# A change to a kernel

A Trainium2 kernel in raw Bass. Each change is traced through the code before it is run; then its result is given, and at the end why.

## The inputs

From the reference program:

~~~python
D_MODEL = 1024
BATCH = 1
SEQ = 1024
DEPTH = 1
DEC_BATCH = 8
DEC_SEQ = 8
PAST_LEN = 4096
PAGE_SIZE = 128
MIX_W = D_MODEL
POOL_W = MIX_W // 2
POOL_WINDOWS = (2, 4, 8, 16)
N_POOL_GROUPS = len(POOL_WINDOWS)
POOL_GROUP_W = POOL_W // N_POOL_GROUPS
POOL_HIST = max(POOL_WINDOWS) - 1
N_HEADS = 8
V_DIM = (MIX_W - POOL_W) // N_HEADS
NOPE_DIM = 64
ROPE_DIM = 32
Q_LORA = D_MODEL // 4
KV_LORA = D_MODEL // 4
IN_W = POOL_W + Q_LORA + KV_LORA + ROPE_DIM
D_FF = 4 * D_MODEL
N_MOD = 6
ROPE_BASE = 10000.0
EPS = 1e-6
Q_BLOCK = 128
SOFTMAX_SCALE = 1.0 / math.sqrt(NOPE_DIM + ROPE_DIM)
NEG_INF = -1e30
kernel_name = "hymba_pool_mla_adaln_decode_step"
_drawn_inputs = setup_inputs
def setup_inputs(seed: int = 0) -> dict:
    key = jax.random.key(seed)
    ks = jax.random.split(key, 32)
    f32 = jnp.float32
    n_pages = PAST_LEN // PAGE_SIZE
    n_used = DEC_BATCH * n_pages
    n_phys = n_used + n_used // 4
    nrm = lambda k, shape, s: jax.random.normal(k, shape, f32) * s
    page_table = jax.random.permutation(ks[0], n_phys)[:n_used].reshape(DEC_BATCH, n_pages).astype(jnp.int32)
    return {
        "x_prompt": nrm(ks[1], (BATCH, SEQ, D_MODEL), 1.0),
        "x_sample": nrm(ks[2], (DEC_BATCH, DEC_SEQ, D_MODEL), 1.0),
        "cache_latent": nrm(ks[3], (DEPTH, n_phys, PAGE_SIZE, KV_LORA), 1.0),
        "cache_krope": nrm(ks[4], (DEPTH, n_phys, PAGE_SIZE, ROPE_DIM), 1.0),
        "state_pool": nrm(ks[5], (DEPTH, DEC_BATCH, POOL_HIST, POOL_W), 1.0),
        "page_table": page_table,
        "c_prompt": nrm(ks[6], (BATCH, D_MODEL), 1.0),
        "c_sample": nrm(ks[7], (DEC_BATCH, D_MODEL), 1.0),
        "w_mod": nrm(ks[8], (DEPTH, D_MODEL, N_MOD * D_MODEL), 0.5 * D_MODEL ** -0.5),
        "b_mod": nrm(ks[9], (DEPTH, N_MOD * D_MODEL), 0.02),
        "g_mix": 1.0 + nrm(ks[10], (DEPTH, D_MODEL), 0.05),
        "w_in": nrm(ks[11], (DEPTH, D_MODEL, IN_W), D_MODEL ** -0.5),
        "g_q": 1.0 + nrm(ks[12], (DEPTH, Q_LORA), 0.05),
        "w_uq": nrm(ks[13], (DEPTH, Q_LORA, N_HEADS, NOPE_DIM + ROPE_DIM), Q_LORA ** -0.5),
        "g_kv": 1.0 + nrm(ks[14], (DEPTH, KV_LORA), 0.05),
        "w_uk": nrm(ks[15], (DEPTH, KV_LORA, N_HEADS, NOPE_DIM), KV_LORA ** -0.5),
        "w_uv": nrm(ks[16], (DEPTH, KV_LORA, N_HEADS, V_DIM), KV_LORA ** -0.5),
        "w_pool": nrm(ks[17], (DEPTH, N_POOL_GROUPS, POOL_GROUP_W, POOL_GROUP_W), POOL_GROUP_W ** -0.5),
        "pool_scale": 1.0 + nrm(ks[18], (DEPTH, POOL_W), 0.1),
        "w_out": nrm(ks[19], (DEPTH, MIX_W, D_MODEL), MIX_W ** -0.5),
        "g_mlp": 1.0 + nrm(ks[20], (DEPTH, D_MODEL), 0.05),
        "w_up": nrm(ks[21], (DEPTH, D_MODEL, D_FF), D_MODEL ** -0.5),
        "w_down": nrm(ks[22], (DEPTH, D_FF, D_MODEL), D_FF ** -0.5),
        "g_final": 1.0 + nrm(ks[23], (D_MODEL,), 0.05),
    }
def setup_inputs(seed=0):
    import zlib
    import numpy as np
    out = dict(_drawn_inputs(seed))
    spreads = {}
    factors = {'cache_latent': 8.0,
     'cache_krope': 8.0,
     'g_q': 8.0,
     'w_uk': 2.96,
     'pool_scale': 3.03,
     'g_mlp': 2.741}
    for name, (base, spread) in spreads.items():
        noise = np.random.default_rng([zlib.crc32(name.encode()), seed]).standard_normal(out[name].shape)
        drawn = base * np.exp(spread * noise) if base else spread * noise
        out[name] = __import__('jax').numpy.asarray(drawn.astype(out[name].dtype))
    for name, factor in factors.items():
        out[name] = (out[name] * factor).astype(out[name].dtype)
    return out
~~~

## The kernel

This version passes the check below. Parts that the changes do not touch are left out, as marked.

~~~python
from contextlib import ExitStack
import concourse.bass as bass
from concourse import mybir
F32 = mybir.dt.float32
F32R = mybir.dt.float32r
I32 = mybir.dt.int32
U32 = mybir.dt.uint32
ALU = mybir.AluOpType
ACT = mybir.ActivationFunctionType
AX_X = mybir.AxisListType.X
RMAX = bass.bass_isa.ReduceOp.max
P = 128
D = 1024
KD = D // P
TP = 1024
PT = TP // P
NB, NS = 8, 8
TS = NB * NS
T = TP + TS
TT = PT + 1
H = 8
DN, DR, DV = 64, 32, 64
DQ = DN + DR
C = 256
CC = C // P
POOL = 512
NG = 4
# ... lines 28 to 30 left out
FF = 4096
FG = 4
# ... lines 33 to 37 left out
BLOCKS = ((0, 384), (384, 384), (768, 320))
PL = TP - BLOCKS[2][0]
NV = 76
V_MIX, V_MLP, V_FIN, V_POOL = 48, 56, 64, 72
# ... lines 42 to 45 left out
M_SH1, M_SC1, M_G1, M_SH2, M_SC2, M_G2 = (KD * j for j in range(6))
MLP_JOBS = [("up", 0), ("up", 1), ("down", 0), ("down", 1), ("up", 2), ("down", 2), ("up", 3), ("down", 3)]
def tile_rows(t):
    return P if t < PT else TS
class Chain:
    def __init__(self, eng, sem, settle=None):
        self.eng, self.sem, self.n, self.loop, self.settle = eng, sem, 0, None, settle
# ... lines 53 to 58 left out
    def enter(self, i, per):
        self.loop, self.start = (i, per), self.n
    def leave(self, times):
        per = self.n - self.start
        assert per == self.loop[1], f"chain raises {per} in the loop, not {self.loop[1]}"
        self.n, self.loop = self.start + per * times, None
def build(nc, x_p, x_s, cache_lat, cache_kr, state, table, c_p, c_s, w_mod, b_mod, g_mix, w_in, g_q, w_uq,
# ... lines 66 to 70 left out
    def sem(name):
        if name not in sems:
            sems[name] = ctx.enter_context(nc.semaphore(name))
        return sems[name]
    def arrive(eng):
        eng.drain().then_inc(sem("stage_done"), 1)
    def barrier(eng, k):
        arrive(eng)
        eng.wait_ge(sem("stage_done"), 5 * k)
# ... lines 80 to 82 left out
    R0 = H0 + 2 * KD * T * 4
    END = 229368
    def at(name, shape, dt, offset):
        n = 4
        for s in shape[1:]:
            n *= s
        assert offset + n <= END, (name, offset + n - END)
        return nc.alloc_sbuf_tensor_at(name, list(shape), dt, offset=offset)
# ... lines 91 to 102 left out
    ones = sm("ones", [P, P])
    modT = sm("modT", [P, 48, 10])
    vecT = sm("vecT", [P, NV])
    A1 = sm("A1", [P, KD, 9])
    A2_at = small[0]
    A2 = sm("A2", [P, KD, 9])
    siluT = sm("siluT", [P, KD, 9])
    eps = sm("eps", [P, 1])
# ... lines 111 to 121 left out
    xT = at("xT", [P, KD, T], F32, X0)
    hhi = at("hhi", [P, KD, T], F32R, H0)
    hlo = at("hlo", [P, KD, T], F32R, H0 + KD * T * 4)
    d_hi, d_lo = hhi[:, KD // 2:, :], hlo[:, KD // 2:, :]
    xstage = at("xstage", [P, 4, D], F32, R0)
# ... lines 127 to 134 left out
    sqb = at("sqb", [P, 2, KD, 384], F32, R0 + 61440)
    rrb = at("rrb", [P, 3, 384], F32, R0 + 86016)
# ... lines 137 to 211 left out
    sn_lo = at("sn_lo", [NS, 64], F32, X0 + 34496)
# ... lines 213 to 216 left out
    lr_lo = at("lr_lo", [P, 3, 512], F32R, R0 + 79872)
    kr_hi = at("kr_hi", [P, 512], F32R, R0 + 86016)
# ... lines 219 to 226 stand in the diff
    wr_lo = at("wr_lo", [P, 2, KD * P], F32R, R0 + 75776)
    wraw = at("wraw", [P, 2, KD * P], F32, R0 + 83968)
# ... lines 229 to 316 stand in the diff
        return mm
    def mod_turn(pe, row, out):
# ... lines 319 to 324 left out
    def _(sp):
# ... lines 326 to 334 left out
                sp.dma_start(ptab[q:q + 4 * PAGES - 3:4, :], table.rearrange("b g -> g b")).then_inc(sem("table_in"), 16)
        for t in range(TT):
            if t >= 4:
                sp.wait_ge(sem("tile_turned"), 2 * (t - 3))
            src = x_p[t * P:t * P + P, :] if t < PT else x_s
            sp.dma_start(xstage[:tile_rows(t), t % 4, :], src).then_inc(sem(f"x_in{t % 4}"), 16)
        w_in3 = w_in.rearrange("(k p) n -> p k n", p=P)
        def load_raw(j):
            if j >= 2:
                sp.wait_ge(sem("split"), j - 1)
            if j < 4:
                dst, src = raw[:, j % 2, :].rearrange("p (k n) -> p k n", k=2), w_in3[:, 2 * j:2 * j + 2, POOL:]
            elif j < 8:
                dst = raw[:, j % 2, 0:KD * P].rearrange("p (k n) -> p k n", k=KD)
                src = w_in3[:, :, (j - 4) * P:(j - 3) * P]
            elif j == 8:
                dst, src = raw[:, 0, 0:CC * H * DV].rearrange("p (k n) -> p k n", k=CC), w_uv.rearrange("(k p) n -> p k n", p=P)
            else:
                dst, src = raw[:, 1, 0:NG * P].rearrange("p (g n) -> p g n", g=NG), w_pool.rearrange("g i o -> i g o")
            sp.dma_start(dst, src).then_inc(sem(f"raw_in{j % 2}"), 16)
# ... lines 355 to 358 left out
        sp.wait_ge(sem("left"), TT)
        sp.wait_ge(sem("right"), TT)
        sp.dma_start(x_scr, xT[:, :, :].rearrange("p k t -> p (k t)")).then_inc(sem("x_kept"), 16)
# ... lines 362 to 364 left out
        barrier(sp, 1)
# ... lines 366 to 372 left out
        sp.dma_start(pool_s[:, 0:HIST - NS, :], state[:, NS:HIST, :]).then_inc(sem("stored"), 16)
        sp.wait_ge(sem("latents"), TT)
        sp.dma_start(lat_p.rearrange("(t p) c -> p t c", p=P), lat[:, 0:PT, :]).then_inc(sem("lat_out"), 16)
# ... lines 376 to 380 left out
        for b in range(NB):
            sp.dma_start(pool_s[b, HIST - NS:HIST, :], hist_s[b * NS:b * NS + NS, :]).then_inc(sem("stored"), 16)
        for t in range(TT):
            sp.wait_ge(sem("q_rotated"), t + 1)
            sp.dma_start(q_scr[t, :tile_rows(t), :], qst[:tile_rows(t), t % 2, :]).then_inc(sem(f"tile_out{t % 2}"), 16)
        sp.wait_ge(sem("tile_out0"), 16 * 5)
        sp.wait_ge(sem("tile_out1"), 16 * 4)
        sp.wait_ge(sem("lat_out"), 64)
        sp.wait_ge(sem("stored"), 16 * (2 + NB))
        barrier(sp, 2)
# ... lines 391 to 402 left out
        barrier(sp, 3)
        sp.dma_start(qs[:, :], q_scr[PT, 0:TS, :]).then_inc(sem("s4_in"), 16)
        sp.dma_start(wuk_all[:, :, :], w_uk.rearrange("(k p) n -> p k n", p=P)).then_inc(sem("s4_in"), 16)
        barrier(sp, 4)
        with sp.Fori(0, NB // 2) as i:
            for u in range(2):
                sp.wait_ge(sem("pv5"), 4 * (2 * i + u) + 4)
# ... lines 410 to 424 stand in the diff
                sp.wait_ge(sem("w_split"), 8 * i + j + 1)
                if kind == "up":
                    sp.dma_start(wraw[:, j % 2, :].rearrange("p (k n) -> p k n", k=KD),
# ... lines 428 to 439 stand in the diff
    def _(g):
        def settle():
            g.sem_inc(sem("settled"), 1)
        chain = Chain(g, sem("pool_chain"), settle)
        def split(hi, lo, src):
            chain(g.tensor_scalar(hi, src, 1.0, 0.0, ALU.mult, ALU.add))
            return g.tensor_tensor(lo, src, hi.bitcast(F32), ALU.subtract)
# ... lines 447 to 451 left out
        def split_raw(j):
            g.wait_ge(sem(f"raw_in{j % 2}"), 16 * (j // 2 + 1))
            if j < 4:
                src = raw[:, j % 2, :].rearrange("p (k n) -> p k n", k=2)
                hi, lo = wv_hi[:, 2 * j:2 * j + 2, :], wv_lo[:, 2 * j:2 * j + 2, :]
            elif j < 9:
# ... lines 458 to 460 left out
                src, hi, lo = raw[:, j % 2, 0:n], wg_hi[:, j % 2, 0:n], wg_lo[:, j % 2, 0:n]
            else:
                g.wait_ge(sem("u_mm"), 12)
                src, hi, lo = raw[:, 1, 0:NG * P], wg_hi[:, 1, 0:NG * P], wg_lo[:, 1, 0:NG * P]
            split(hi, lo, src).then_inc(sem("split"), 1)
        g.wait_ge(sem("tile_turned"), 2 * TT)
# ... lines 467 to 469 left out
        barrier(g, 1)
# ... lines 471 to 494 left out
        def split_v(hh, slot, q):
# ... lines 496 to 498 left out
            src = v_all[:, 2 * q:2 * q + 2, bass.ds(hh * DV, DV)]
# ... lines 500 to 534 left out
        def gather(b, u):
# ... lines 536 to 538 left out
            g.indirect_dma_start(pkr[:, u, :, :].rearrange("p r c -> p (r c)"), None, kr_rows,
                                 bass.IndirectOffsetOnAxis(idx_c[:, u, 4:5], 0)).then_inc(sem(f"pkr_in{u}"), 16)
            for j in range(4):
# ... lines 542 to 544 left out
                g.indirect_dma_start(page[:, u, 8 * j:8 * j + 8, :].rearrange("p r c -> p (r c)"), None, lat_rows,
                                     bass.IndirectOffsetOnAxis(idx_c[:, u, j:j + 1], 0)).then_inc(sem(f"page_in{u}{j}"), 16)
# ... lines 547 to 560 left out
        barrier(g, 5)
        g.sem_inc(sem("wo_split"), 2)
        with g.Fori(0, KD // 2) as i:
            chain.enter(i, 2)
            for u in range(2):
                g.wait_ge(sem(f"wo_in{u}"), 16 * i + 16)
                g.wait_ge(sem("wo_mm"), 2 * i + u + 1)
# ... lines 568 to 574 stand in the diff
            for j, (kind, f) in enumerate(MLP_JOBS):
                g.wait_ge(sem(f"w_in{j % 2}"), 64 * i + 16 * (j // 2 + 1))
                if kind == "up":
                    g.wait_ge(sem("up_mm"), 4 * i + f + 1)
                    hi, lo = wr_hi[:, f % 2, :], wr_lo[:, f % 2, :]
                else:
                    if f == 0:
                        g.wait_ge(sem("down_mm"), 8 * i + 1)
                    hi, lo = wd_hi[:, f, :], wd_lo[:, f, :]
# ... lines 584 to 590 stand in the diff
        pe.wait_ge(sem("vec_in"), 16 * 5)
# ... lines 592 to 596 left out
        def modulations(n):
# ... lines 598 to 600 left out
            if n >= 2:
                pe.wait_ge(sem("mod_ev"), n - 1)
            mod_matmuls(pe, wmod[:, n % 2, :, :], bank(4 + n % 2)).then_inc(sem("mod_mm"), 1)
        def mods_turned(n):
            pe.wait_ge(sem("mod_row"), n + 1)
            mod_turn(pe, modrow[:, n % 2, :], bank(4 + n % 2)).then_inc(sem("mod_turned"), 1)
        for t in range(TT):
            n = tile_rows(t)
            pe.wait_ge(sem(f"x_in{t % 4}"), 16 * (t // 4 + 1))
            if t >= 2:
                pe.wait_ge(sem("left"), t - 1)
                pe.wait_ge(sem("right"), t - 1)
            for half in range(2):
                for c in range(4):
                    f = 4 * half + c
                    mm = pe.transpose(bank(2 * (t % 2) + half)[:, c * P:c * P + n],
                                      xstage[:n, t % 4, f * P:f * P + P], ident[:n, :n])
                mm.then_inc(sem("tile_turned"), 1)
            if t in (3, 5):
# ... lines 620 to 626 stand in the diff
        mods_turned(3)
        arrive(pe)
        pe.wait_ge(sem("hist_in"), 16)
        pe.wait_ge(sem("n_root"), 2)
# ... lines 631 to 634 left out
        for t in range(TT):
# ... lines 636 to 638 left out
            if t % 3 == 0:
                pe.wait_ge(sem("h_ready"), t // 3 + 1)
# ... lines 641 to 649 left out
        for m in range(NG):
            pe.wait_ge(sem("split"), 5 + m)
            if m == 1:
                pe.wait_ge(sem("hist_ev"), 1)
                pe.wait_ge(sem("latents"), TT)
# ... lines 655 to 769 left out
        def values(hh, u, w):
# ... lines 771 to 774 left out
            for j in range(4 * w + 4):
                c0 = max(0, j - 4 * w) * P
# ... lines 777 to 780 left out
        def heads(i, last):
            for u in range(2):
# ... lines 783 to 788 left out
                pe.wait_ge(sem("mod_ev"), hh + 4)
                group = 0
                for t in range(PT):
# ... lines 792 to 797 left out
                    if t == 7 and not (last and u):
                        turn_q(hh + 1)
                    group = turn(hh, t, group)
                    if t == 4:
                        values(hh, u, 0)
# ... lines 803 to 808 stand in the diff
        make_k(0)
        with pe.Fori(0, H // 2 - 1) as i:
            heads(i, False)
        heads(H // 2 - 1, True)
        barrier(pe, 3)
# ... lines 814 to 831 left out
        barrier(pe, 4)
        pe.sem_inc(sem("pv5"), 8)
        pe.sem_inc(sem("s_done"), 1)
        pe.sem_inc(sem("s5_mm"), 3)
        def turn_unit(b, u, turns, unit):
# ... lines 837 to 840 left out
            for k in range(4):
                if kind == "rope":
                    r = 16 * n + 4 * k
                    src = pkr[:, u, r:r + 4, :].rearrange("p r c -> p (r c)")
                else:
                    src = page[:, u, 2 * n + k // 2, (k % 2) * P:(k % 2) * P + P]
# ... lines 847 to 886 left out
            pe.sem_inc(sem("settled"), 1)
# ... lines 888 to 917 left out
        barrier(pe, 5)
# ... lines 919 to 924 left out
        mm.then_inc(sem("at_mm"), 1)
        pe.wait_ge(sem("at_lo"), 1)
        def gemm(wh, wl, x_hi, x_lo, banks, chunks):
            for c in range(chunks):
                for q, (w, x) in enumerate(products(wh(c), wl(c), x_hi, x_lo)):
                    for b, (c0, N) in blocks():
                        mm = pe.matmul(bank(banks + b)[:, :N], w, x[:, c, c0:c0 + N],
                                       start=(c == 0 and q == 0), stop=(c == chunks - 1 and q == 2))
            return mm
        pe.sem_inc(sem("wo_mm"), 2)
        with pe.Fori(0, KD // 2) as i:
            for u in range(2):
                pe.wait_ge(sem("wo_split"), 2 * i + u + 3)
# ... lines 938 to 976 stand in the diff
            for half in range(2):
                for c in range(4):
# ... lines 979 to 984 stand in the diff
        act.wait_ge(sem("c_copied"), 1)
        act.activation(cE[:, :, :], cT[:, :, :], ACT.Exp, scale=-1.0).then_inc(sem("c_exp"), 1)
        def mod_row(n):
# ... lines 988 to 990 left out
            act.activation(modrow[:, n % 2, :], bank(4 + n % 2)[0:9, :], ACT.Copy).then_inc(sem("mod_row"), 1)
        def mod_rows():
            mod_row(2)
            mod_row(3)
        for t in range(TT):
            n = tile_rows(t)
            act.wait_ge(sem("tile_turned"), 2 * t + 1)
            act.activation(xT[:, 0:4, t * P:t * P + n],
                           bank(2 * (t % 2)).rearrange("p (k n) -> p k n", k=4)[:, :, 0:n], ACT.Copy)\
               .then_inc(sem("left"), 1)
            if t in (3, 5):
                mod_row(t // 2 - 1)
        act.wait_ge(sem("cst_ready"), 1)
# ... lines 1004 to 1010 stand in the diff
                       bank(7)[:, 0:NG * NB * HIST].rearrange("p (g b t) -> p g b t", g=NG, b=NB), ACT.Copy)\
           .then_inc(sem("hist_ev"), 1)
        for t in range(TT):
            n = tile_rows(t)
            act.wait_ge(sem("tok_mm"), t + 1)
            for half in range(2):
                chain(act.activation(junk[:n, :], bank(2 * (t % 2) + half)[:n, 0:C], ACT.Square,
# ... lines 1018 to 1032 left out
        for t in range(TT):
# ... lines 1034 to 1040 left out
            act.activation(kr_dst, bank(5 + t % 2)[0:DR, 0:n], ACT.Copy).then_inc(sem("turned_hi"), 1)
# ... lines 1042 to 1063 left out
        for g in range(NG):
            act.wait_ge(sem("pool_mm"), g + 1)
            for b, (c0, N) in blocks():
                act.activation(hhi[:, g, c0:c0 + N], bank(U_BANKS[g % 2][b])[:, 0:N], ACT.Copy,
                               scale=vecT[:, V_POOL + g:V_POOL + g + 1]).then_inc(sem("pool_hi"), 1)
# ... lines 1069 to 1095 left out
        def heads(i, last):
            for u in range(2):
                hh = 2 * i + u
                group = 0
                for t in range(PT):
# ... lines 1101 to 1105 left out
                    if t >= 1:
                        group = turned_hi(hh, t - 1, group)
# ... lines 1108 to 1148 left out
        def unit_hi(b, unit):
            kind, n = UNITS[unit]
            act.wait_ge(sem("t_mm"), 18 * b + unit + 1)
            if kind == "rope":
                act.wait_ge(sem("s5_mm"), 16 * b + 8 * n + 3)
                dst = kr_hi[:, :]
            else:
                act.wait_ge(sem("s5_mm"), 16 * b + max(n + 1, 3))
                dst = lr_hi[:, n % 3, :]
# ... lines 1158 to 1164 left out
        def exponentials(b, u, k):
            r0, r1 = EXP_PARTS[k]
            act.wait_ge(sem("sub5"), 3 * b + k + 1)
            act.activation(s_sb[u][:, r0:r1, :], s_sb[u][:, r0:r1, :], ACT.Exp, scale=SCALE).then_inc(sem("exp5"), 1)
        def phase(b, u, a, w):
# ... lines 1170 to 1183 left out
            act.activation(sn_lo[:, :], bank(5)[0:NS, 64:128], ACT.Copy).then_inc(sem("sn_lo_done"), 1)
        phase(-1, 1, True, False)
        with act.Fori(0, NB // 2 - 1) as i:
            phase(2 * i, 0, True, True)
            phase(2 * i + 1, 1, True, True)
        phase(NB - 2, 0, True, True)
# ... lines 1190 to 1200 stand in the diff
                    act.wait_ge(sem("up_mm"), 4 * i + f + 3)
                    act.wait_ge(sem("g_sq"), 12 * i + k + 1)
# ... lines 1203 to 1216 stand in the diff
        tt = v.tensor_tensor
        v.wait_ge(sem("consts"), 16)
# ... lines 1219 to 1221 left out
        v.tensor_copy(mask_new[:, :], cst[0:NS, K_NEW:K_NEW + 64])
        v.memset(eps[:, :], EPS)
        v.memset(ones[:, :], 1.0).then_inc(sem("cst_ready"), 1)
# ... lines 1225 to 1234 left out
        tt(siluT[:, :, :], cT[:, :, :], cE[:, :, :], ALU.mult).then_inc(sem("silu"), 1)
# ... lines 1236 to 1239 left out
        def mod_in(n):
            v.wait_ge(sem("mod_turned"), n + 1)
            modulate(4 * n, bank(4 + n % 2)).then_inc(sem("mod_ev"), 1)
        for t in range(TT):
            n = tile_rows(t)
            v.wait_ge(sem("tile_turned"), 2 * t + 2)
            v.tensor_copy(xT[:, 4:8, t * P:t * P + n],
                          bank(2 * (t % 2) + 1).rearrange("p (k n) -> p k n", k=4)[:, :, 0:n]).then_inc(sem("right"), 1)
            if t in (4, 6):
                mod_in(t // 2 - 2)
# ... lines 1250 to 1261 stand in the diff
            h = DR // 2
            tt(t1, x, cos.to_broadcast(shape) if shape else cos, ALU.mult)
            tt(t2[..., 0:h], x[..., h:], sin[..., 0:h].to_broadcast(shape[:-1] + [h]) if shape else sin[..., 0:h], ALU.mult)
            chain(tt(t2[..., h:], x[..., 0:h], sin[..., h:].to_broadcast(shape[:-1] + [h]) if shape else sin[..., h:],
                     ALU.mult))
            return tt(out, t1, t2, ALU.add)
        for t in range(TT):
# ... lines 1269 to 1271 left out
            left, right = bank(2 * (t % 2)), bank(2 * (t % 2) + 1)
# ... lines 1273 to 1278 left out
        def pool_raw(g):
            v.wait_ge(sem("u_ev"), g + 1)
            src, src_s = ue_p[:, g, :], ue_s[:, g, :, :]
# ... lines 1282 to 1382 left out
        def heads(i, last):
            for u in range(2):
                hh = 2 * i + u
                group = 0
                for t in range(PT):
# ... lines 1388 to 1394 left out
                    if t >= 2:
                        group = turned_lo(hh, t - 2, group)
# ... lines 1397 to 1399 left out
                group = turned_lo(hh, PT - 2, group)
# ... lines 1401 to 1408 left out
                    .then_inc(sem("mod_ev"), 1)
# ... lines 1410 to 1505 left out
        barrier(v, 5)
        v.wait_ge(sem("at_hi"), 1)
        tt(hlo[:, 4:8, TP:T], bank(6)[:, 0:4 * TS].rearrange("p (k n) -> p k n", k=4), hhi[:, 4:8, TP:T].bitcast(F32),
           ALU.subtract).then_inc(sem("at_lo"), 1)
# ... lines 1510 to 1512 left out
        def residual(banks, n, m):
# ... lines 1514 to 1517 left out
            tt(x[:, :, TP:T], x[:, :, TP:T], tmp_s[:, :].unsqueeze(1), ALU.add)
            for b, (c0, N) in blocks():
                w = PL if b == 2 else N
                last = v.scalar_tensor_tensor(out=x[:, :, c0:c0 + w], in0=bank(banks + b)[:, 0:w].unsqueeze(1),
                                              scalar=gate, in1=x[:, :, c0:c0 + w], op0=ALU.mult, op1=ALU.add)
            return last
# ... lines 1524 to 1529 stand in the diff
                n = 2 * i + u
# ... lines 1531 to 1544 stand in the diff
                    v.wait_ge(sem("relu"), 12 * i + k + 1)
                    tt(gt[:, k % 2, 0:N], rt[:, k % 2, 0:N], rt[:, k % 2, 0:N], ALU.mult).then_inc(sem("g_sq"), 1)
                    v.wait_ge(sem("g_hi"), 12 * i + k + 1)
# ... lines 1548 to 1566 stand in the diff
               state_pool=(8, 15, 512), page_table=(8, 32), c_prompt=(1, 1024), c_sample=(8, 1024), w_mod=(1024, 6144),
               b_mod=(48, 128), g_mix=(8, 128), w_in=(1024, 1056), g_q=(256,), w_uq=(256, 768), g_kv=(256,),
# ... lines 1569 to 1605 left out
    for name, shape, _ in _OUTS:
# ... lines 1607 to 1612 left out
~~~

## The check

Each version is built for the chip and then run in the instruction-level simulator with its race detector on. The run must end, and the outputs must be finite and agree with the reference within bounds. A version can fail by a data race, a semaphore race, a deadlock, NaN or inf, wrong values, a read of memory that it has not written, or a refusal by the build. The simulator fills memory that was never written with NaN and refuses most reads of bytes that still belong to an earlier tile.

## Change 1, to the kernel above

~~~diff
--- before.py
+++ after.py
@@ -219,8 +219,14 @@
     kr_lo = at("kr_lo", [P, 512], F32R, R0 + 88064)
     g_hi = at("g_hi", [P, FG, T], F32R, R0)
     g_lo = at("g_lo", [P, FG, T], F32R, R0 + 17408)
-    sqb2 = at("sqb2", [P, 2, KD, 384], F32, R0)
-    rrb2 = at("rrb2", [P, 3, 384], F32, R0 + 24576)
+    zs = at("zs", [P, KD, TS], F32, R0)
+    acc1 = at("acc1", [P, T], F32, R0 + 4096)
+    sqc1 = at("sqc1", [P, 2, T], F32, R0 + 8448)
+    rr1 = at("rr1", [P, T], F32, R0 + 17152)
+    z = at("z", [P, 3, TP], F32, R0 + 21504)
+    acc2 = at("acc2", [P, T], F32, R0 + 67584)
+    sqc2 = at("sqc2", [P, 2, T], F32, R0 + 71936)
+    rr2 = at("rr2", [P, 2 * TT], F32, R0 + 80640)
     wd_hi = at("wd_hi", [P, FG, D], F32R, R0 + 34816)
     wd_lo = at("wd_lo", [P, FG, D], F32R, R0 + 51200)
     wr_hi = at("wr_hi", [P, 2, KD * P], F32R, R0 + 67584)
@@ -229,88 +235,82 @@
     rt = at("rt", [P, 2, 384], F32, R0 + 92160)
     gt = at("gt", [P, 2, 384], F32, R0 + 95232)
     tmp_s = at("tmp_s", [P, TS], F32, R0 + 98304)
-    yst = at("yst", [P, 2, D], F32, R0 + 34816)
+    yst = at("yst", [P, 4, D], F32, R0 + 34816)
     psa = ctx.enter_context(nc.psum_tensor("psa", [P, 8 * 512], F32))
     def bank(i):
         return psa[:, 512 * i:512 * i + 512]
     block = block_ctx.enter_context(nc.Block())
     def blocks():
         return enumerate(BLOCKS)
-    def norm_bufs(k):
-        return (sqb, rrb) if k == 0 else (sqb2, rrb2)
-    def norm_act(act, k, chain, B, x_ready, between=None):
-        sq, rr = norm_bufs(k)
+    def norm_act(act, x_ready, between):
         def root(b):
             N = BLOCKS[b][1]
-            act.wait_ge(sem("n_total"), 3 * k + b + 1)
-            act.activation(rr[:, b, :N], bank(6 + b % 2)[:, :N], ACT.Sqrt, bias=eps[:, :], scale=1.0 / D)\
+            act.wait_ge(sem("n_total"), b + 1)
+            act.activation(rrb[:, b, :N], bank(6 + b % 2)[:, :N], ACT.Sqrt, bias=eps[:, :], scale=1.0 / D)\
                .then_inc(sem("n_root"), 1)
         for b, (c0, N) in blocks():
             x_ready(act, b)
             if b == 2:
-                act.wait_ge(sem("n_total"), 3 * k + 1)
-            act.activation(sq[:, b % 2, :, :N], xT[:, :, c0:c0 + N], ACT.Square).then_inc(sem("n_sq"), 1)
+                act.wait_ge(sem("n_total"), 1)
+            act.activation(sqb[:, b % 2, :, :N], xT[:, :, c0:c0 + N], ACT.Square).then_inc(sem("n_sq"), 1)
             if b >= 1:
                 root(b - 1)
         root(2)
-        if k == 2:
-            return
-        if between:
-            between()
+        between()
         for b, (c0, N) in blocks():
             n = PL if b == 2 else N
             for c in range(KD):
-                act.wait_ge(sem("n_t"), 25 * k + 8 * b + c + 1)
-                act.activation(hhi[:, c, c0:c0 + n], sq[:, b % 2, c, :n], ACT.Identity,
-                               bias=modT[:, B + c, 0:1]).then_inc(sem("n_hi"), 1)
-        act.wait_ge(sem("n_t"), 25 * k + 25)
-        act.activation(hhi[:, :, TP:T], sq[:, 0, :, PL:PL + TS], ACT.Copy).then_inc(sem("n_hi"), 1)
-    def norm_pe(pe, k):
-        sq, _ = norm_bufs(k)
+                act.wait_ge(sem("n_t"), 8 * b + c + 1)
+                act.activation(hhi[:, c, c0:c0 + n], sqb[:, b % 2, c, :n], ACT.Identity,
+                               bias=modT[:, M_SH1 + c, 0:1]).then_inc(sem("n_hi"), 1)
+        act.wait_ge(sem("n_t"), 25)
+        act.activation(hhi[:, :, TP:T], sqb[:, 0, :, PL:PL + TS], ACT.Copy).then_inc(sem("n_hi"), 1)
+    def norm_pe(pe):
         for b, (c0, N) in blocks():
-            pe.wait_ge(sem("n_sum"), 3 * k + b + 1)
+            pe.wait_ge(sem("n_sum"), b + 1)
             if b == 2:
-                pe.wait_ge(sem("n_root"), 3 * k + 1)
-            pe.matmul(bank(6 + b % 2)[:, :N], ones[:, :], sq[:, b % 2, 0, :N], start=True, stop=True)\
+                pe.wait_ge(sem("n_root"), 1)
+            pe.matmul(bank(6 + b % 2)[:, :N], ones[:, :], sqb[:, b % 2, 0, :N], start=True, stop=True)\
               .then_inc(sem("n_total"), 1)
-    def norm_dve(v, k, chain, A, B, ready):
-        sq, rr = norm_bufs(k)
+    def sample_scale(v, chain, t, x, rr, A, B):
+        t4 = t.rearrange("p k (b s) -> p k b s", b=NB)
+        chain(v.tensor_tensor(t, x, rr.unsqueeze(1).to_broadcast([P, KD, TS]), ALU.mult))
+        chain(v.tensor_tensor(t4, t4, A[:, :, 1:9].unsqueeze(3).to_broadcast([P, KD, NB, NS]), ALU.mult))
+        return v.tensor_tensor(t4, t4, modT[:, B:B + KD, 1:9].unsqueeze(3).to_broadcast([P, KD, NB, NS]), ALU.add)
+    def norm_dve(v, chain, ready):
         for b, (c0, N) in blocks():
-            v.wait_ge(sem("n_sq"), 3 * k + b + 1)
-            s = sq[:, b % 2, :, :]
+            v.wait_ge(sem("n_sq"), b + 1)
+            s = sqb[:, b % 2, :, :]
             chain(v.tensor_tensor(s[:, 0:4, :N], s[:, 0:4, :N], s[:, 4:8, :N], ALU.add))
             chain(v.tensor_tensor(s[:, 0:2, :N], s[:, 0:2, :N], s[:, 2:4, :N], ALU.add))
             v.tensor_tensor(s[:, 0, :N], s[:, 0, :N], s[:, 1, :N], ALU.add).then_inc(sem("n_sum"), 1)
         for b, (c0, N) in blocks():
-            v.wait_ge(sem("n_root"), 3 * k + b + 1)
-            chain(v.reciprocal(rr[:, b, :N], rr[:, b, :N]))
-        ready(v)
+            v.wait_ge(sem("n_root"), b + 1)
+            chain(v.reciprocal(rrb[:, b, :N], rrb[:, b, :N]))
+        ready()
         for b, (c0, N) in blocks():
-            n = PL if b == 2 and k < 2 else N
+            n = PL if b == 2 else N
             for c in range(KD):
-                out = xT[:, c, c0:c0 + n] if k == 2 else sq[:, b % 2, c, :n]
-                scale = vecT[:, V_FIN + c:V_FIN + c + 1] if k == 2 else A[:, c, 0:1]
-                v.scalar_tensor_tensor(out=out, in0=xT[:, c, c0:c0 + n], scalar=scale, in1=rr[:, b, :n],
-                                       op0=ALU.mult, op1=ALU.mult).then_inc(sem("n_t"), 1)
-            if k == 2:
-                continue
+                v.scalar_tensor_tensor(out=sqb[:, b % 2, c, :n], in0=xT[:, c, c0:c0 + n], scalar=A1[:, c, 0:1],
+                                       in1=rrb[:, b, :n], op0=ALU.mult, op1=ALU.mult).then_inc(sem("n_t"), 1)
             if b == 2:
-                t = sq[:, 0, :, PL:PL + TS]
-                t4 = t.rearrange("p k (b s) -> p k b s", b=NB)
-                chain(v.tensor_tensor(t, xT[:, :, TP:T], rr[:, 2, PL:PL + TS].unsqueeze(1).to_broadcast([P, KD, TS]),
-                                      ALU.mult))
-                chain(v.tensor_tensor(t4, t4, A[:, :, 1:9].unsqueeze(3).to_broadcast([P, KD, NB, NS]), ALU.mult))
-                v.tensor_tensor(t4, t4, modT[:, B:B + KD, 1:9].unsqueeze(3).to_broadcast([P, KD, NB, NS]), ALU.add)\
-                 .then_inc(sem("n_t"), 1)
+                t = sqb[:, 0, :, PL:PL + TS]
+                sample_scale(v, chain, t, xT[:, :, TP:T], rrb[:, 2, PL:PL + TS], A1, M_SH1).then_inc(sem("n_t"), 1)
             for c in range(KD):
-                v.wait_ge(sem("n_hi"), 25 * k + 8 * b + c + 1)
-                last = v.scalar_tensor_tensor(out=hlo[:, c, c0:c0 + n], in0=sq[:, b % 2, c, :n],
-                                              scalar=modT[:, B + c, 0:1], in1=hhi[:, c, c0:c0 + n].bitcast(F32),
+                v.wait_ge(sem("n_hi"), 8 * b + c + 1)
+                last = v.scalar_tensor_tensor(out=hlo[:, c, c0:c0 + n], in0=sqb[:, b % 2, c, :n],
+                                              scalar=modT[:, M_SH1 + c, 0:1], in1=hhi[:, c, c0:c0 + n].bitcast(F32),
                                               op0=ALU.add, op1=ALU.subtract)
             if b == 2:
-                v.wait_ge(sem("n_hi"), 25 * k + 25)
+                v.wait_ge(sem("n_hi"), 25)
                 last = v.tensor_tensor(hlo[:, :, TP:T], t, hhi[:, :, TP:T].bitcast(F32), ALU.subtract)
             last.then_inc(sem("h_ready"), 1)
+    def square(act, n, slot, k, sqc, x):
+        act.wait_ge(sem("n_add"), 8 * (k - 1) + n + 1)
+        act.activation(sqc[:, slot:slot + 1, :], x, ACT.Square).then_inc(sem("n_sq"), 1)
+    def add_square(v, n, slot, k, acc, sqc):
+        v.wait_ge(sem("n_sq"), 3 + 8 * (k - 1) + n + 1)
+        v.tensor_tensor(acc[:, :], acc[:, :], sqc[:, slot, :], ALU.add).then_inc(sem("n_add"), 1)
     def mod_matmuls(pe, w, out, chunks=range(KD)):
         for c in chunks:
             mm = pe.matmul(out[0:9, :], siluT[:, c, :], w[:, c, :], start=(c == 0), stop=(c == KD - 1))
@@ -410,15 +410,12 @@
                 sp.dma_start(lat_new[:, u, :], lat_s[bass.ds((2 * i + u) * NS, NS), :]).then_inc(sem(f"new_in{u}"), 16)
         barrier(sp, 5)
         sp.dma_start(wuv_all[:, :, :], w_uv.rearrange("(k p) n -> p k n", p=P)).then_inc(sem("wuv_in"), 16)
-        sp.wait_ge(sem("at_mm"), 1)
-        sp.dma_start(xT[:, :, :].rearrange("p k t -> p (k t)"), x_scr).then_inc(sem("x_back"), 16)
         w_out3 = w_out.rearrange("(k p) n -> p k n", p=P)
         with sp.Fori(0, KD // 2) as i:
             for u in range(2):
                 sp.wait_ge(sem("wo_split"), 2 * i + u + 1)
                 sp.dma_start(wraw[:, u, :].rearrange("p (k n) -> p k n", k=KD),
                              w_out3[:, :, bass.ds((2 * i + u) * P, P)]).then_inc(sem(f"wo_in{u}"), 16)
-        barrier(sp, 6)
         w_up3 = w_up.rearrange("(k p) n -> p k n", p=P)
         with sp.Fori(0, FF // (FG * P)) as i:
             for j, (kind, f) in enumerate(MLP_JOBS):
@@ -428,12 +425,11 @@
                                  w_up3[:, :, bass.ds((FG * i + f) * P, P)]).then_inc(sem(f"w_in{j % 2}"), 16)
                 else:
                     sp.dma_start(wraw[:, j % 2, :], w_down[bass.ds((FG * i + f) * P, P), :]).then_inc(sem(f"w_in{j % 2}"), 16)
-        barrier(sp, 7)
         for t in range(TT):
             sp.wait_ge(sem("left"), TT + t + 1)
             sp.wait_ge(sem("right"), TT + t + 1)
             dst = y_p[t * P:t * P + P, :] if t < PT else y_s
-            sp.dma_start(dst, yst[:tile_rows(t), t % 2, :]).then_inc(sem(f"tile_out{t % 2}"), 16)
+            sp.dma_start(dst, yst[:tile_rows(t), t % 4, :]).then_inc(sem(f"tile_out{t % 2}"), 16)
         sp.wait_ge(sem("tile_out0"), 16 * 10)
         sp.wait_ge(sem("tile_out1"), 16 * 8)
     @block.gpsimd
@@ -568,7 +564,7 @@
                 settle()
                 split(wr_hi[:, u, :], wr_lo[:, u, :], wraw[:, u, :]).then_inc(sem("wo_split"), 1)
             chain.leave(KD // 2)
-        barrier(g, 6)
+        g.wait_ge(sem("wo_mm"), 2 + KD)
         g.sem_inc(sem("w_split"), 2)
         with g.Fori(0, FF // (FG * P)) as i:
             chain.enter(i, 8)
@@ -584,7 +580,6 @@
                 settle()
                 split(hi, lo, wraw[:, j % 2, :]).then_inc(sem("w_split"), 1)
             chain.leave(FF // (FG * P))
-        barrier(g, 7)
     @block.tensor
     def _(pe):
         pe.wait_ge(sem("cst_ready"), 1)
@@ -620,7 +615,7 @@
                 modulations(t // 2 - 1)
             if t in (4, 6):
                 mods_turned(t // 2 - 2)
-        norm_pe(pe, 0)
+        norm_pe(pe)
         modulations(2)
         modulations(3)
         mods_turned(2)
@@ -803,6 +798,7 @@
                 if not (last and u):
                     make_k(hh + 1)
                 pe.wait_ge(sem("o_sum"), 2 * hh + 3)
+                pe.sem_inc(sem("settled"), 1)
                 mod_turn(pe, modrow[:, 0, :], bank(2)).then_inc(sem("mod_turned"), 1)
                 values(hh, u, 1)
         turn_q(0)
@@ -938,39 +934,46 @@
                 pe.wait_ge(sem("wo_ev"), 2 * i + u + 1)
                 gemm(lambda c: wr_hi[:, u, c * P:c * P + P], lambda c: wr_lo[:, u, c * P:c * P + P],
                      hhi, hlo, 3 * u, KD).then_inc(sem("wo_mm"), 1)
-        norm_pe(pe, 1)
-        barrier(pe, 6)
+        pe.wait_ge(sem("n_add"), 2 + KD)
+        pe.wait_ge(sem("wo_ev"), 2 + KD)
+        for b, (c0, N) in blocks():
+            pe.matmul(bank((6, 7, 0)[b])[:, :N], ones[:, :], acc1[:, c0:c0 + N], start=True, stop=True)\
+              .then_inc(sem("n_total"), 1)
+        pe.wait_ge(sem("n_root"), 6)
         pe.sem_inc(sem("up_mm"), 2)
         pe.sem_inc(sem("down_mm"), 1)
-        with pe.Fori(0, FF // (FG * P)) as i:
+        def group(i, last):
             for f in range(FG):
                 pe.wait_ge(sem("w_split"), 8 * i + MLP_JOBS.index(("up", f)) + 3)
                 if f < 2:
                     pe.wait_ge(sem("down_ev"), 8 * i + f + 1)
                 else:
                     pe.wait_ge(sem("relu"), 12 * i + 3 * (f - 1))
-                gemm(lambda c: wr_hi[:, f % 2, c * P:c * P + P], lambda c: wr_lo[:, f % 2, c * P:c * P + P],
-                     hhi, hlo, 3 * (f % 2), KD).then_inc(sem("up_mm"), 1)
+                def up_of(c):
+                    if f == 0:
+                        pe.wait_ge(sem("h_ready"), 3 + c + 1)
+                    return wr_hi[:, f % 2, c * P:c * P + P]
+                gemm(up_of, lambda c: wr_lo[:, f % 2, c * P:c * P + P], hhi, hlo, 3 * (f % 2), KD)\
+                    .then_inc(sem("up_mm"), 1)
             for n in range(KD):
                 if n < 2:
                     pe.wait_ge(sem("relu"), 12 * i + 9 + 3 * n)
                 else:
                     pe.wait_ge(sem("down_ev"), 8 * i + n + 1)
-                def w_of(w):
-                    def pick(c):
-                        if n == 0:
-                            pe.wait_ge(sem("w_split"), 8 * i + MLP_JOBS.index(("down", c)) + 3)
-                            pe.wait_ge(sem("g_lo"), 12 * i + 3 * c + 3)
-                        return w[:, c, n * P:n * P + P]
-                    return pick
-                gemm(w_of(wd_hi), lambda c: wd_lo[:, c, n * P:n * P + P], g_hi, g_lo, 3 * (n % 2), FG)\
+                def down_of(c):
+                    if n == 0:
+                        pe.wait_ge(sem("w_split"), 8 * i + MLP_JOBS.index(("down", c)) + 3)
+                        pe.wait_ge(sem("g_lo"), 12 * i + 3 * c + 3)
+                    return wd_hi[:, c, n * P:n * P + P]
+                gemm(down_of, lambda c: wd_lo[:, c, n * P:n * P + P], g_hi, g_lo, 3 * (n % 2), FG)\
                     .then_inc(sem("down_mm"), 1)
-        barrier(pe, 7)
-        norm_pe(pe, 2)
-        for t in range(TT):
+        with pe.Fori(0, FF // (FG * P) - 1) as i:
+            group(i, False)
+        group(FF // (FG * P) - 1, True)
+        pe.wait_ge(sem("down_ev"), 2 + 8 * FF // (FG * P))
+        pe.wait_ge(sem("x_scaled"), KD)
+        def y_tile(t):
             n = tile_rows(t)
-            if t % 3 == 0:
-                pe.wait_ge(sem("n_t"), 50 + 8 * (t // 3 + 1))
             if t >= 2:
                 pe.wait_ge(sem("left"), TT + t - 1)
                 pe.wait_ge(sem("right"), TT + t - 1)
@@ -979,6 +982,13 @@
                     mm = pe.transpose(bank(2 * (t % 2) + half)[:n, c * P:c * P + P],
                                       xT[:, 4 * half + c, t * P:t * P + n], ident[:, :])
                 mm.then_inc(sem("tile_turned"), 1)
+        pe.wait_ge(sem("n_add"), 2 + 2 * KD)
+        for t in range(TT):
+            n = tile_rows(t)
+            mm = pe.matmul(bank(6)[:n, 2 * t:2 * t + 2], acc2[:, t * P:t * P + n], ones[:, 0:2], start=True, stop=True)
+        mm.then_inc(sem("n_total"), 1)
+        for t in range(TT):
+            y_tile(t)
     @block.scalar
     def _(act):
         chain = Chain(act, sem("act_chain"))
@@ -1004,7 +1014,7 @@
         def x_loaded(eng, b):
             eng.wait_ge(sem("left"), 3 * (b + 1))
             eng.wait_ge(sem("right"), 3 * (b + 1))
-        norm_act(act, 0, chain, M_SH1, x_loaded, mod_rows)
+        norm_act(act, x_loaded, mod_rows)
         barrier(act, 1)
         act.wait_ge(sem("hist_turned"), 1)
         act.activation(ue_s[:, :, :, 0:HIST],
@@ -1190,11 +1200,25 @@
         phase(NB - 1, 1, False, True)
         barrier(act, 5)
         act.wait_ge(sem("at_mm"), 1)
+        act.dma_start(xT[:, :, :].rearrange("p k t -> p (k t)"), x_scr).then_inc(sem("x_back"), 16)
         act.activation(hhi[:, 4:8, TP:T], bank(6)[:, 0:4 * TS].rearrange("p (k n) -> p k n", k=4), ACT.Copy)\
            .then_inc(sem("at_hi"), 1)
-        norm_act(act, 1, chain, M_SH2, lambda eng, b: eng.wait_ge(sem("wo_ev"), 2 + KD))
-        barrier(act, 6)
-        with act.Fori(0, FF // (FG * P)) as i:
+        with act.Fori(0, KD // 2) as i:
+            for u in range(2):
+                n = 2 * i + u
+                act.wait_ge(sem("wo_ev"), n + 3)
+                square(act, n, u, 1, sqc1, xT[:, bass.ds(n, 1), :])
+        for b, (c0, N) in blocks():
+            act.wait_ge(sem("n_total"), 3 + b + 1)
+            act.activation(rr1[:, c0:c0 + N], bank((6, 7, 0)[b])[:, :N], ACT.Sqrt, bias=eps[:, :], scale=1.0 / D)\
+               .then_inc(sem("n_root"), 1)
+        act.wait_ge(sem("n_t"), 26)
+        act.activation(hhi[:, :, TP:T], zs[:, :, :], ACT.Copy).then_inc(sem("n_hi"), 1)
+        for c in range(KD):
+            act.wait_ge(sem("n_t"), 27 + c)
+            act.activation(hhi[:, c, 0:TP], z[:, c % 3, :], ACT.Identity, bias=modT[:, M_SH2 + c, 0:1])\
+               .then_inc(sem("n_hi"), 1)
+        def group(i, last):
             for f in range(FG):
                 for b, (c0, N) in blocks():
                     k = 3 * f + b
@@ -1203,14 +1227,28 @@
                     act.activation(rt[:, k % 2, 0:N], bank(3 * (f % 2) + b)[:, 0:N], ACT.Relu).then_inc(sem("relu"), 1)
                     act.wait_ge(sem("relu"), 12 * i + k + 1)
                     act.activation(g_hi[:, f, c0:c0 + N], rt[:, k % 2, 0:N], ACT.Square).then_inc(sem("g_hi"), 1)
-        barrier(act, 7)
-        norm_act(act, 2, chain, None, lambda eng, b: None)
+            if last:
+                for n in range(KD):
+                    act.wait_ge(sem("down_ev"), 8 * i + n + 3)
+                    square(act, n, n % 2, 2, sqc2, xT[:, n:n + 1, :])
+                    act.wait_ge(sem("n_sq"), 3 + KD + n + 1)
+                    act.activation(xT[:, n, :], xT[:, n, :], ACT.Copy, scale=vecT[:, V_FIN + n:V_FIN + n + 1])\
+                       .then_inc(sem("x_scaled"), 1)
+        with act.Fori(0, FF // (FG * P) - 1) as i:
+            group(i, False)
+        group(FF // (FG * P) - 1, True)
+        act.wait_ge(sem("n_total"), 7)
+        act.activation(rr2[:, 0:2 * PT], bank(6)[:, 0:2 * PT], ACT.Sqrt, bias=eps[:, :], scale=1.0 / D)
+        act.activation(rr2[0:TS, 2 * PT:], bank(6)[0:TS, 2 * PT:2 * TT], ACT.Sqrt, bias=eps[0:TS, :], scale=1.0 / D)\
+           .then_inc(sem("n_root"), 1)
+        act.wait_ge(sem("n_inv"), 1)
         for t in range(TT):
             n = tile_rows(t)
             act.wait_ge(sem("tile_turned"), 2 * TT + 2 * t + 1)
-            if t >= 2:
-                act.wait_ge(sem(f"tile_out{t % 2}"), 16 * (t // 2 + 5 - t % 2))
-            act.activation(yst[:n, t % 2, 0:512], bank(2 * (t % 2))[:n, :], ACT.Copy).then_inc(sem("left"), 1)
+            if t >= 4:
+                act.wait_ge(sem(f"tile_out{t % 2}"), 16 * (t // 2 + 4 - t % 2))
+            act.activation(yst[:n, t % 4, 0:512], bank(2 * (t % 2))[:n, :], ACT.Copy, scale=rr2[:n, 2 * t:2 * t + 1])\
+               .then_inc(sem("left"), 1)
     @block.vector
     def _(v):
         chain = Chain(v, sem("dve_chain"))
@@ -1250,12 +1288,12 @@
         def scaled(A, m, g):
             chain(v.tensor_scalar_add(A[:, :, :], modT[:, m:m + KD, 0:9], 1.0))
             chain(tt(A[:, :, :], A[:, :, :], vecT[:, g:g + KD].unsqueeze(2).to_broadcast([P, KD, 9]), ALU.mult))
-        def mods_ready(eng):
+        def mods_ready():
             mod_in(2)
             mod_in(3)
-            eng.wait_ge(sem("mod_ev"), 4)
+            v.wait_ge(sem("mod_ev"), 4)
             scaled(A1, M_SC1, V_MIX)
-        norm_dve(v, 0, chain, A1, M_SH1, mods_ready)
+        norm_dve(v, chain, mods_ready)
         barrier(v, 1)
         v.wait_ge(sem("rows_in"), 64)
         def rotate(out, x, cos, sin, t1, t2, shape):
@@ -1524,6 +1562,10 @@
         spread_gate(M_G1)
         v.wait_ge(sem("x_back"), 16)
         v.sem_inc(sem("wo_ev"), 2)
+        v.sem_inc(sem("n_add"), 2)
+        scaled(A2, M_SC2, V_MLP)
+        v.wait_ge(sem("at_mm"), 1)
+        chain(v.memset(acc1[:, :], 0.0))
         with v.Fori(0, KD // 2) as i:
             chain.enter(i, 2)
             for u in range(2):
@@ -1531,14 +1573,32 @@
                 v.wait_ge(sem("wo_mm"), n + 3)
                 v.wait_ge(sem("wo_ev"), n + 2)
                 residual(3 * u, n, M_G1).then_inc(sem("wo_ev"), 1)
+                add_square(v, n, u, 1, acc1, sqc1)
             chain.leave(KD // 2)
-        norm_dve(v, 1, chain, A2, M_SH2, lambda eng: scaled(A2, M_SC2, V_MLP))
         spread_gate(M_G2)
-        barrier(v, 6)
+        v.wait_ge(sem("wo_ev"), 2 + KD)
         v.sem_inc(sem("g_sq"), 2)
         v.sem_inc(sem("down_ev"), 2)
-        with v.Fori(0, FF // (FG * P)) as i:
-            chain.enter(i, KD)
+        for b, (c0, N) in blocks():
+            v.wait_ge(sem("n_root"), 3 + b + 1)
+            chain(v.reciprocal(rr1[:, c0:c0 + N], rr1[:, c0:c0 + N]))
+        sample_scale(v, chain, zs[:, :, :], xT[:, :, TP:T], rr1[:, TP:T], A2, M_SH2).then_inc(sem("n_t"), 1)
+        def scale_x(c):
+            if c >= 3:
+                v.wait_ge(sem("h_ready"), 3 + c - 2)
+            v.scalar_tensor_tensor(out=z[:, c % 3, :], in0=xT[:, c, 0:TP], scalar=A2[:, c, 0:1], in1=rr1[:, 0:TP],
+                                   op0=ALU.mult, op1=ALU.mult).then_inc(sem("n_t"), 1)
+        scale_x(0)
+        v.wait_ge(sem("n_hi"), 26)
+        tt(hlo[:, :, TP:T], zs[:, :, :], hhi[:, :, TP:T].bitcast(F32), ALU.subtract)
+        for c in range(KD):
+            if c + 1 < KD:
+                scale_x(c + 1)
+            v.wait_ge(sem("n_hi"), 27 + c)
+            v.scalar_tensor_tensor(out=hlo[:, c, 0:TP], in0=z[:, c % 3, :], scalar=modT[:, M_SH2 + c, 0:1],
+                                   in1=hhi[:, c, 0:TP].bitcast(F32), op0=ALU.add, op1=ALU.subtract)\
+             .then_inc(sem("h_ready"), 1)
+        def group(i, last):
             for f in range(FG):
                 for b, (c0, N) in blocks():
                     k = 3 * f + b
@@ -1548,19 +1608,31 @@
                     v.wait_ge(sem("g_sq"), 12 * i + k + 3)
                     tt(g_lo[:, f, c0:c0 + N], gt[:, k % 2, 0:N], g_hi[:, f, c0:c0 + N].bitcast(F32), ALU.subtract)\
                         .then_inc(sem("g_lo"), 1)
+            if last:
+                v.wait_ge(sem("up_mm"), 4 * i + 6)
+                chain(v.memset(acc2[:, :], 0.0))
             for n in range(KD):
                 v.wait_ge(sem("down_mm"), 8 * i + n + 2)
                 v.wait_ge(sem("down_ev"), 8 * i + n + 2)
                 residual(3 * (n % 2), n, M_G2).then_inc(sem("down_ev"), 1)
-            chain.leave(FF // (FG * P))
-        barrier(v, 7)
-        norm_dve(v, 2, chain, None, None, lambda eng: None)
+                if last:
+                    add_square(v, n, n % 2, 2, acc2, sqc2)
+        with v.Fori(0, FF // (FG * P) - 1) as i:
+            chain.enter(i, KD)
+            group(i, False)
+            chain.leave(FF // (FG * P) - 1)
+        group(FF // (FG * P) - 1, True)
+        v.wait_ge(sem("n_root"), 7)
+        v.reciprocal(rr2[:, 0:2 * PT], rr2[:, 0:2 * PT])
+        v.reciprocal(rr2[0:TS, 2 * PT:], rr2[0:TS, 2 * PT:]).then_inc(sem("n_inv"), 1)
+        v.wait_ge(sem("n_inv"), 1)
         for t in range(TT):
             n = tile_rows(t)
             v.wait_ge(sem("tile_turned"), 2 * TT + 2 * t + 2)
-            if t >= 2:
-                v.wait_ge(sem(f"tile_out{t % 2}"), 16 * (t // 2 + 5 - t % 2))
-            v.tensor_copy(yst[:n, t % 2, 512:], bank(2 * (t % 2) + 1)[:n, :]).then_inc(sem("right"), 1)
+            if t >= 4:
+                v.wait_ge(sem(f"tile_out{t % 2}"), 16 * (t // 2 + 4 - t % 2))
+            v.tensor_scalar(yst[:n, t % 4, 512:], bank(2 * (t % 2) + 1)[:n, :], rr2[:n, 2 * t:2 * t + 1], 1.0,
+                            ALU.mult, ALU.mult).then_inc(sem("right"), 1)
     block_ctx.close()
     ctx.close()
 _SHAPES = dict(x_prompt=(1024, 1024), x_sample=(64, 1024), cache_latent=(320, 128, 256), cache_krope=(320, 128, 32),
~~~

### Trace

1. Hunks in order.
- Buffers: `sqb2`, `rrb2` go. `zs`, `acc1`, `sqc1`, `rr1`, `z`, `acc2`, `sqc2`, `rr2` arrive, all over R0. `yst` grows to four slots.
- Norm helpers: specialised to norm 0. `sample_scale`, `square` and `add_square` are new, with semaphore `n_add`.
- sp: the `x_back` load moves to the scalar queue. Barriers 6 and 7 go. The y stores use slot `t % 4` but still `tile_out{t % 2}`.
- gpsimd: barrier 6 becomes a wait on `wo_mm`; barrier 7 goes.
- PE: one `settled` increment in `heads`. Norm 1 sums use banks 6, 7, 0. The MLP is peeled into `group`. Final sums go to bank 6 and y transposes to banks 0-3.
- act and vector: squares are spread through the residuals. Norm 1 goes per chunk through `z`. `xT` is scaled in place (`x_scaled`), then `rr2`, `n_inv` and the y copies.

2. Bytes from R0, with T = 1088: `zs` 0-2048, `acc1` 4096-8448, `sqc1` 8448-17152, `rr1` 17152-21504, `z` 21504-33792. All lie below `wd_hi` at 34816 and inside `g_hi`/`g_lo` (0-34816). `acc2` 67584-71936, `sqc2` 71936-80640 and `rr2` 80640-80712 lie over `wr_hi`/`wr_lo` (67584-83968), below `wraw`. `yst` 34816-51200 is exactly `wd_hi`. Nothing reaches past the old extent.

3. Is `xT` reloaded too early? The scalar engine passes barrier 5 and `at_mm` 1 before the DMA, the same conditions sp had. The vector engine waits for `x_back` 16 before residuals. `acc1` is cleared after `at_mm`, and `chain` holds the next use. `A2` is now written earlier in the stage; `A2_at = small[0]` hints at an alias whose use is left out, so nothing is concluded there.

4. Norm 1 accumulation. `n_add` starts at 2 and `square` waits for n+1. For n=0 and 1 that passes at once; n=2 needs 3, so add 0 is done before slot 0 is rewritten; n=7 needs 8, so adds 0-5 are done and slot 1's add 5 is covered. `wo_ev` n+3 is the increment of residual n. `n_sq` stands at 3 and `add_square` waits for 4+n. Between two adds to `acc1`, the next residual has a chained operation, which completes after the previous add. The two chain increments per trip still equal `enter(i, 2)`.

5. PE waits for `n_add` 10 and `wo_ev` 10, then writes banks 6, 7 and 0. Bank 0 was last read by residual 6. `n_total` goes 3 to 6, act waits for 4, 5, 6, and `n_root` goes 3 to 6. PE waits for 6 before the up product rewrites bank 0. No bank conflict.

6. Norm 1 output. `n_t` is 25, the samples make 26 and chunk c makes 27+c; `n_hi` has the same counts. `scale_x(3)` waits for `h_ready` 4, so chunk 0's `hlo` has read slot 0, and act's read was already covered by `n_hi` 27. The middle call c=5 needs 6 and the last, c=7, needs 8, chunk 4's increment. At those calls, chunks through c-2 have been issued, so neither waits on a future instruction. PE takes chunk c at `h_ready` 4+c and at no earlier count.

7. Can `g_hi` destroy `rr1` or `sqc1` early? Act writes it after `up_mm` 3, which needs the first up product, hence `h_ready` 11. All reads of `zs`, `z` and `rr1` precede that. Closed by `pe.wait_ge(sem("h_ready"), 3 + c + 1)`.

8. Barrier 6's other job was protecting `wraw` and `wr_*`. Pool waits for `wo_mm` 10 before `w_split` gains 2. The last product waited for `wo_split` 10, so the last split had completed and `wraw` is free when sp sees `w_split` 1.

9. The peeled MLP, 7 loop trips plus i=7. `down_ev` starts at 2, is 58 at i=7 and ends at 66, and PE waits for 2+64=66. The `acc2` clear waits for `up_mm` 4·7+6=34, equal to 2+32, so the weight slots under it are dead. `square` n waits for `n_add` 9+n against 10 plus adds done, so add n-2 is complete. The in-place scaling waits for `n_sq` 12+n, that square's own increment. `residual` supplies one chained operation per n, 8 per group, as `enter(i, KD)` says.

10. Final statistics. PE waits for `x_scaled` 8 and `n_add` 18. Each product gives [n,2] in bank 6 at columns 2t, 2t+1. `start=True` clears only written bits, not data, as the Trainium skill's PSUM page says. `n_total` 7, `n_root` 7 and `n_inv` 1 agree. The root reads only 64 partitions for tile 8, those written. Scaling the rows after the transpose equals the old normalisation.

11. Is `yst` free of earlier owners? It covers `wd_hi`, whose last reader is down product n=7. Tile 0's copy follows `tile_turned`, which follows `down_ev` 66. Yes.

12. Slot reuse in `yst`. The store is `sp.dma_start(dst, yst[:tile_rows(t), t % 4, :]).then_inc(sem(f"tile_out{t % 2}"), 16)`. The copy waits `if t >= 4: act.wait_ge(sem(f"tile_out{t % 2}"), 16 * (t // 2 + 4 - t % 2))`. After q the counters are 80 and 64. For t=4 the wait is 16·6=96, meant as store 0. For t=5 it is 16·5=80, store 1. For t=8 it is 128, meant as stores 0, 2 and 4. As sums these are right. Which increments can meet them?

13. Follow t=4. Store 0 is issued after `left`/`right` 10, and store 2 after 12. Nothing in sp waits for store 0 before issuing store 2, since copy 2 no longer waits for it. Both can be in flight on `tile_out0`, which can reach 96 with, say, 12 increments from store 0 and 4 from store 2. The Trainium skill's DMA page states that each transfer's increments arrive separately from its engines, that completion is not FIFO per issuing engine, and that two transfers in flight sharing one semaphore make such a wait unsound. Sharing the SP queue does not close it.

14. Does another wait order store 0 before copy 4? Copy 4 waits for `tile_turned` 27, whose PE gates are `left`/`right` TT+3; those are copies, not stores. The old version waited at t=2 for store 0 before filling and storing tile 2, leaving one transfer per parity outstanding. The new one allows two. The same holds at t=5 on `tile_out1`, and at t=6, 7 and 8. The consequence is an overwrite of `yst` slot 0 while store 0 still reads it, but the ambiguous wait is the cause and is met first.

15. Weighing. Layout, banks, the `n_*` counts and the removal of barriers 6 and 7 close. One fault stands: four staging slots on two completion semaphores. It exists by construction, though its numeric damage depends on timing. A detector that takes DMAs of one queue as ordered would let it by, which leaves a real chance of a pass. The forecast is a semaphore race on `tile_out0` at the wait for tile 4, with the data race on `yst` behind it.

Verdict before the run: it fails with a semaphore race (chance of passing: 38 in 100).

### Result

The version failed with a semaphore race.

~~~text
SemaphoreRace: Activation (I-8268) waits for semaphore $125 tile_out0 >= 96, which can be met by SP (I-502) (incremented it to 96) and also by SP (I-508) (incremented it to 112): on hardware the wait may pass after either.
~~~

## Trying a fix

Steps 12 to 14 found this. The Activation wait for `tile_out0` >= 96 is the one at t=4; the SP increments to 96 and 112 belong to the stores of tiles 0 and 2, both possibly in flight. Each `yst` slot needs its own count.

~~~diff
--- before.py
+++ after.py
@@ -430,7 +430,7 @@
             sp.wait_ge(sem("right"), TT + t + 1)
             dst = y_p[t * P:t * P + P, :] if t < PT else y_s
-            sp.dma_start(dst, yst[:tile_rows(t), t % 4, :]).then_inc(sem(f"tile_out{t % 2}"), 16)
-        sp.wait_ge(sem("tile_out0"), 16 * 10)
-        sp.wait_ge(sem("tile_out1"), 16 * 8)
+            sp.dma_start(dst, yst[:tile_rows(t), t % 4, :]).then_inc(sem(f"x_in{t % 4}"), 16)
+        for u in range(4):
+            sp.wait_ge(sem(f"x_in{u}"), 16 * 2 * ((TT + 3 - u) // 4))
     @block.gpsimd
     def _(g):
@@ -1247,5 +1247,5 @@
             act.wait_ge(sem("tile_turned"), 2 * TT + 2 * t + 1)
             if t >= 4:
-                act.wait_ge(sem(f"tile_out{t % 2}"), 16 * (t // 2 + 4 - t % 2))
+                act.wait_ge(sem(f"x_in{t % 4}"), 16 * ((TT + 3 - t % 4) // 4 + t // 4))
             act.activation(yst[:n, t % 4, 0:512], bank(2 * (t % 2))[:n, :], ACT.Copy, scale=rr2[:n, 2 * t:2 * t + 1])\
                .then_inc(sem("left"), 1)
@@ -1631,5 +1631,5 @@
             v.wait_ge(sem("tile_turned"), 2 * TT + 2 * t + 2)
             if t >= 4:
-                v.wait_ge(sem(f"tile_out{t % 2}"), 16 * (t // 2 + 4 - t % 2))
+                v.wait_ge(sem(f"x_in{t % 4}"), 16 * ((TT + 3 - t % 4) // 4 + t // 4))
             v.tensor_scalar(yst[:n, t % 4, 512:], bank(2 * (t % 2) + 1)[:n, :], rr2[:n, 2 * t:2 * t + 1], 1.0,
                             ALU.mult, ALU.mult).then_inc(sem("right"), 1)
~~~

The input loads leave `x_in0` at 48 and the other three at 32, so tile 4 waits for 64, tiles 5 to 7 for 48 and tile 8 for 80. The next store on each counter is issued only after both copies that wait on it. The final waits become 96 and 64. No semaphore is added. The risks are a left-out use of `x_in0` to `x_in3` and a later fault that the stop hid. A pass is likely. Chance of passing: 85 in 100.

The patched version passed the check.

The pass confirms that the waits of 64, 48 and 80 and the closing 96 and 64 agree; it is a simulator pass, as the patched version was not run on a chip. The patch cures the fault: each `yst` slot has one store in flight on its counter. All four slots stay in use and no overlap is given up. That no left-out line uses `x_in0` to `x_in3` was a guess, which the forecast names as a risk.

## Why change 1 failed

The deciding rule is in the Trainium skill's DMA page: with two DMAs in flight on one semaphore, a wait for the first one's count can be met by the second one's increments. Where a wait counts a DMA still in flight, an increment that it did not count is safe only when it is ordered after the wait or after the increments counted. Store 2 was ordered after neither once copy 2 stopped waiting for store 0; that wait had protected these lines.

A chip could be harmed: by that page the wait may pass while store 0 still reads `yst` slot 0, which copy 4 then overwrites.

The trace in hindsight. The forecast was right. Steps 12 to 14 decided it: the recounted waits (96, 80, 128), the 80 and 64 left by the q stores, and the absence of any wait between stores 0 and 2 all hold. Steps 4 and 9 rested on left-out lines of `residual` for the chained operation. The result settles step 15's doubt about a detector that orders DMAs of one queue: this one did not accept the shared count. The second fault named, the overwrite of `yst` behind the wait, is absent from the patched version, since each slot waits on its own semaphore.

To carry over. When a change deepens a DMA staging buffer, check, for each wait on a completion semaphore, whether a transfer that the wait does not count can now be in flight on it; a wait whose total is right can still be met by that transfer's increments. A wait that counts every transfer on the semaphore, such as `sp.wait_ge(sem("stored"), 16 * (2 + NB))`, may share one.
